# A change to a kernel

A Trainium2 kernel in Tile. Each change is traced through the code before it is run; then its result is given, and at the end why.

## The inputs

From the reference program:

~~~python
D_MODEL = 2048
BATCH = 1
SEQ = 256
DEPTH = 2
EXPAND = 2
D_INNER = EXPAND * D_MODEL
CONV_K = 4
EPS = 1e-6
LRU_WIDTH = D_INNER // 2
LRU_BLOCKS = 16
LRU_BLOCK = LRU_WIDTH // LRU_BLOCKS
LRU_C = 8.0
MLSTM_WIDTH = D_INNER - LRU_WIDTH
MLSTM_HEADS = 4
MLSTM_DV = MLSTM_WIDTH // MLSTM_HEADS
MLSTM_DQK = MLSTM_DV // 2
MLSTM_CHUNK = 64
MLSTM_GATE_IN = MLSTM_HEADS * (2 * MLSTM_DQK + MLSTM_DV)
EVEN_IN = LRU_WIDTH + MLSTM_WIDTH + D_INNER
SSD_HEADDIM = 64
SSD_HEADS = D_INNER // SSD_HEADDIM
SSD_GROUPS = 8
SSD_HPG = SSD_HEADS // SSD_GROUPS
SSD_STATE = 128
SSD_CHUNK = 128
SSD_CONV_DIM = D_INNER + 2 * SSD_GROUPS * SSD_STATE
SSD_IN = D_INNER + SSD_CONV_DIM + SSD_HEADS
N_EVEN = (DEPTH + 1) // 2
N_ODD = DEPTH // 2
HEAD_DIM = 128
ATTN_WIDTH = D_MODEL // 2
N_Q_HEADS = ATTN_WIDTH // HEAD_DIM
N_KV_HEADS = max(1, N_Q_HEADS // 4)
GQA_GROUP = N_Q_HEADS // N_KV_HEADS
KV_WIDTH = N_KV_HEADS * HEAD_DIM
WINDOW = 128
BLOCK = 128
GMLP_HEAD_DIM = 128
CHUNK = 128
def setup_inputs(seed=0):
    out = dict(first_inputs(seed))
    for name, value in second_inputs(seed + 1).items():
        if name != "x":
            out[name + "_2"] = value
    return out
def setup_inputs(seed=0):
    import zlib
    import numpy as np
    out = dict(_drawn_inputs(seed))
    spreads = {}
    factors = {'e_lru_ba': 8.0,
     'e_lru_bx': 8.0,
     'e_conv_m_b': 6.547,
     'e_m_norm': 3.795,
     'norm1_g_2': 3.575,
     'q_norm_g_2': 8.0,
     'k_norm_g_2': 8.0,
     'sink_2': 8.0,
     'sgu_ln_g_2': 8.0,
     'sgu_ln_b_2': 8.0,
     'b_s_2': 7.673,
     'attn_out_g_2': 5.511,
     'sgu_out_g_2': 6.337,
     'norm2_g_2': 5.491,
     'conv_b_2': 8.0}
    for name, (base, spread) in spreads.items():
        noise = np.random.default_rng([zlib.crc32(name.encode()), seed]).standard_normal(out[name].shape)
        drawn = base * np.exp(spread * noise) if base else spread * noise
        out[name] = __import__('jax').numpy.asarray(drawn.astype(out[name].dtype))
    for name, factor in factors.items():
        out[name] = (out[name] * factor).astype(out[name].dtype)
    return out
~~~

## The kernel

This version passes the check below. Parts that the changes do not touch are left out, as marked.

~~~python
from contextlib import ExitStack
import numpy as np
import concourse.bass as bass
import concourse.tile as tile
from concourse import mybir
from concourse._compat import with_exitstack
from concourse.masks import make_identity
F32 = mybir.dt.float32
F32R = mybir.dt.float32r
AF = mybir.ActivationFunctionType
ALU = mybir.AluOpType
AX = mybir.AxisListType
# ... lines 13 to 17 left out
_WIDTHS = [
    ("e_norm", 16), ("cmw", 64), ("cmb", 16), ("wif", 256), ("bif", 8), ("clw", 64), ("clb", 16),
    ("lba", 16), ("lbx", 16), ("lam", 16), ("mnorm", 16), ("o_norm", 16), ("cw", 192), ("cb", 48),
# ... lines 21 to 27 left out
COL = {}
# ... lines 29 to 33 left out
FIRST = COL["wif"][0]
# ... lines 35 to 37 left out
def tile_kernel(ctx: ExitStack, tc: tile.TileContext, d: dict, out, stop_after=None):
    nc = tc.nc
    V, A, G, PE = nc.vector, nc.scalar, nc.gpsimd, nc.tensor
# ... lines 41 to 44 left out
    g2p = ctx.enter_context(tc.tile_pool(name="g2p", bufs=26))
    smp = ctx.enter_context(tc.tile_pool(name="smp", bufs=2))
    psm = ctx.enter_context(tc.tile_pool(name="psm", bufs=2, space=bass.MemoryType.PSUM))
    psa = ctx.enter_context(tc.tile_pool(name="psa", bufs=4, space=bass.MemoryType.PSUM))
# ... lines 49 to 55 stand in the diff
    ones = const.tile([128, 256], F32, name="ones")
    V.memset(ones, 1.0)
    mhalf = const.tile([128, 8], F32, name="mhalf")
    V.memset(mhalf, -0.5)
    def col(name, i, n=1):
        o, w = COL[name]
        return pc[:, o + i : o + i + n]
    def kt(name, dtype=F32R):
        return ktp.tile([128, 4, 2, 256], dtype, tag="kt", name=name)
    def g2(shape, name, dtype=F32):
        return g2p.tile(shape, dtype, tag="g2", name=name)
# ... lines 67 to 69 left out
        return psa.tile(shape, F32, tag="aux", name=name)
    def main_ps():
        return psm.tile([128, 2, 512], F32, tag="mm", name="mm")
    def hi_lo(hi, lo, src):
# ... lines 74 to 88 stand in the diff
        for j in range(0, nk, per):
            h = hlp.tile([128, 1024], F32R, tag="h", name="h")
            l = hlp.tile([128, 1024], F32R, tag="l", name="l")
            hi_lo(h, l, raw[:, j * n : (j + per) * n])
            for i in range(per):
                yield h[:, i * n : i * n + n], l[:, i * n : i * n + n]
    def fm_stream(w, b, c0, nc_):
        for a in range(0, nc_, 2):
# ... lines 97 to 104 left out
            tick()
    def tm_stream(w, b, nu):
        for u in range(nu):
            raw = rawp.tile([128, 2048], F32, tag="raw", name="raw")
            nc.sync.dma_start(out=raw, in_=w[b, u])
            for j, (h, l) in enumerate(split(raw, 4, 512)):
# ... lines 111 to 117 stand in the diff
        for k, h, l in ks:
            x = part(xt, k)
            for f in range(2):
                fs = slice(f * 128, f * 128 + 128)
                PE.matmul(ps[:, f], h[:, fs], x.rearrange("p a t -> p (a t)"), start=(k == 0),
                          stop=False, skip_group_check=True)
                PE.matmul(ps[:, f, 0:256], l[:, fs], x[:, 0], start=False, stop=(k == nk - 1),
                          skip_group_check=True)
        return ps
    def fm_block(w, b, xt, c0=0, nc_=4):
        return fm_mul(fm_stream(w, b, c0, nc_), 4 * nc_, xt)
    def tm_mul(ks, nk, xt):
        ps = main_ps()
        for k, h, l in ks:
            x = part(xt, k)
            for n, (xi, w) in enumerate(((0, h), (0, l), (1, h))):
                for t in range(2):
                    PE.matmul(ps[:, t], x[:, xi, t * 128 : t * 128 + 128], w,
                              start=(k == 0 and n == 0), stop=(k == nk - 1 and n == 2))
        return ps
    def tm_block(w, b, xt, nu=4):
        return tm_mul(tm_stream(w, b, nu), 4 * nu, xt)
    def rsqrt_of(dst, src, scale):
        n = src.shape[-1]
        G.tensor_scalar(dst, src, scale, EPS, ALU.mult, ALU.add)
        G.tensor_tensor(out=dst, in0=dst, in1=mhalf[:, :n], op=ALU.pow)
    def square_sum(src, acc):
        junk = g2(list(src.shape), "junk")
        A.activation(out=junk, in_=src, func=AF.Square, accum_out=acc)
# ... lines 147 to 153 stand in the diff
                V.tensor_scalar(diag[:, t * 128 : t * 128 + 128], ident, self.r[:, t : t + 1], None,
                                ALU.mult)
            yield
            p = aux([128, 256], "rbp")
            PE.matmul(p, ones[:, 0:128], diag, start=True, stop=True)
# ... lines 159 to 175 stand in the diff
            if i:
                G.tensor_tensor(out=acc, in0=acc, in1=sq, op=ALU.add)
        def block(self, i):
            x = xres[:, 2 * i : 2 * i + 2]
            if self.final:
                self.squares(x, self.acc1, i)
                for f in range(2):
                    V.tensor_scalar(x[:, f], x[:, f], col(self.final, 2 * i + f), None, ALU.mult)
            self.squares(x, self.acc, i)
            if i % 2 == 0:
                self.xt[i // 2] = kt(f"xt{i // 2}")
            for f in range(2):
                g = col(self.gain, 2 * i + f)
                hi, lo = (self.xt[i // 2][:, 2 * (i % 2) + f, a] for a in range(2))
# ... lines 190 to 199 stand in the diff
                p = aux([128, 2], "nsp")
                for t in range(2):
                    for f in range(2):
                        PE.matmul(p[:, t : t + 1], acc[:, f, t * 128 : t * 128 + 128], ones[:, 0:1],
# ... lines 204 to 209 left out
            if self.final:
                ss1 = sums(self.acc1, "nsum1")
                rsqrt_of(s1.r, ss1, 1.0 / DM)
                G.tensor_tensor(out=ss, in0=ss, in1=s1.r, op=ALU.mult)
                G.tensor_tensor(out=ss, in0=ss, in1=s1.r, op=ALU.mult)
                rsqrt_of(s.r, ss, 1.0 / DM)
                G.tensor_tensor(out=s.r, in0=s.r, in1=s1.r, op=ALU.mult)
                yield from s.spread()
                yield from s1.spread()
                for i in range(4):
                    yield
                    x = xres[:, 4 * i : 4 * i + 4]
                    V.tensor_tensor(out=x, in0=x, in1=s1.wide(4), op=ALU.mult)
            else:
                rsqrt_of(s.r, ss, 1.0 / DM)
                yield from s.spread()
    def add_block(ps, i):
        x = xres[:, 2 * i : 2 * i + 2]
        for a in range(2):
            V.tensor_tensor(out=x, in0=x, in1=ps[:, :, a * 256 : a * 256 + 256], op=ALU.add)
    def project(w, xt, c0, nc_, after=None):
        for i in range(8):
            add_block(fm_block(w, i, xt, c0, nc_), i)
            if after is not None:
# ... lines 234 to 249 left out
    def evac(dst, ps, s):
        A.activation(out=dst, in_=ps[:, :, 256:512], func=AF.Copy)
        V.tensor_tensor(out=dst, in0=ps[:, :, 0:256], in1=dst, op=ALU.add)
        V.tensor_tensor(out=dst, in0=dst, in1=s.wide(2), op=ALU.mult)
    def causal_in(ps, s, name):
        u = g2([128, 2, 259], name)
        G.memset(u[:, :, 0:3], 0.0)
        evac(u[:, :, 3:259], ps, s)
        return u
    def causal_conv(u, wname, bname, f0, nf, name):
        o = g2([128, 2, 256], name)
        for f in range(2):
            w = lambda tap: col(wname, tap * nf + f0 + f)
            A.activation(out=o[:, f], in_=u[:, f, 3:259], func=AF.Identity,
                         scale=w(3), bias=col(bname, f0 + f))
            for tap in range(3):
                V.scalar_tensor_tensor(
                    out=o[:, f], in0=u[:, f, tap : tap + 256], scalar=w(tap), in1=o[:, f],
                    op0=ALU.mult, op1=ALU.add,
                )
        return o
    def log1p_exp(out, x, np_):
        e = g2([128, 256], "l1pe")[:np_, : x.shape[-1]]
        w = g2([128, 256], "l1pw")[:np_, : x.shape[-1]]
        A.activation(out=e, in_=x, func=AF.Exp)
        V.tensor_scalar(w, e, 1.0, None, ALU.add)
        A.activation(out=out, in_=w, func=AF.Ln)
        V.scalar_tensor_tensor(out=e, in0=w, scalar=-1.0, in1=e, op0=ALU.add, op1=ALU.subtract)
        V.reciprocal(w, w)
        V.tensor_tensor(out=e, in0=e, in1=w, op=ALU.mult)
        V.tensor_tensor(out=out, in0=out, in1=e, op=ALU.subtract)
    def layer_even(xt, s, nxt):
# ... lines 282 to 290 stand in the diff
            if i == 0:
                xms.append(kt(f"xmhl{j}"))
                xcs.append(kt(f"xmchl{j}"))
            xm, xc = xms[j], xcs[j]
            u = causal_in(ps, s, f"xm{j}")
# ... lines 296 to 299 left out
        def head_qk(j, i):
            dst, scale = ((qs, 1.0), (ks, 1.0 / 16.0))[i]
            ps = fm_block(d["e_qk"], 2 * j + i, [xcs[j]], 0, 1)
            o = g2([128, 2, 256], f"qk{i}{j}")
            A.activation(out=o, in_=ps[:, :, 256:512], func=AF.Copy, scale=scale)
            V.scalar_tensor_tensor(out=o, in0=ps[:, :, 0:256], scalar=scale, in1=o,
# ... lines 306 to 312 stand in the diff
                    "p (h t c) -> p h t c", h=2, t=2))
            pv = tm_block(d["e_vo"], 2 * j, [xms[j]], 1)
            for t in range(2):
                A.activation(out=vs[-1][:, j % 2, t], in_=pv[:, t], func=AF.Copy)
            po = tm_block(d["e_vo"], 2 * j + 1, [xms[j]], 1)
            o = [g2([128, 512], f"og{j}") for _ in range(2)]
            for t in range(2):
                A.activation(out=o[t], in_=po[:, t], func=AF.Sigmoid)
            og.append(o)
        def head_gates(j):
            v = vs[j // 2][:, j % 2]
            vt = [None, None]
            for q in range(2):
                yield
                vt[q] = g2([128, 2, 256], f"vt{j}")
                p = aux([128, 2, 256], "vtp")
                for f in range(2):
                    for t in range(2):
                        PE.transpose(
                            p[:, f, t * 128 : t * 128 + 128],
                            v[:, t, (2 * q + f) * 128 : (2 * q + f + 1) * 128], ident,
                        )
                V.tensor_copy(out=vt[q], in_=p)
            yield
            pg = aux([128, 2, 8], "pg")
            chunks = [(qs[j][:, 0], 2 * j), (qs[j][:, 1], 2 * j + 1), (ks[j][:, 0], 8 + 2 * j),
                      (ks[j][:, 1], 9 + 2 * j)]
            chunks += [(vt[f // 2][:, f % 2], 16 + 4 * j + f) for f in range(4)]
            for t in range(2):
                for n, (a, c_) in enumerate(chunks):
                    PE.matmul(pg[:, t], a[:, t * 128 : t * 128 + 128], wif[:, c_],
                              start=(n == 0 and t == 0), stop=(n == 7), skip_group_check=True)
            V.tensor_tensor(out=gsum, in0=gsum, in1=pg, op=ALU.add)
        hs = sm([128, 2, 4], "mhs", bufs=1)
        def core():
# ... lines 348 to 350 left out
            for i in range(2):
                for t in range(2):
                    PE.transpose(pr[0:4, i, t * 128 : t * 128 + 128], gsum[:, t, 4 * i : 4 * i + 4],
# ... lines 354 to 359 left out
            log1p_exp(gc, tmp, 4)
# ... lines 361 to 363 left out
            V.tensor_tensor_scan(out=gc, data0=on, data1=tmp, initial=0.0, op0=ALU.mult, op1=ALU.add)
            V.tensor_tensor(out=av, in0=ig, in1=gc, op=ALU.subtract)
            V.tensor_tensor_scan(out=mx, data0=on, data1=av, initial=0.0, op0=ALU.mult, op1=ALU.max)
            V.tensor_tensor(out=tmp, in0=gc, in1=mx, op=ALU.add)
# ... lines 368 to 371 left out
            for _ in range(4):
# ... lines 373 to 382 left out
            def weigh(h):
                q, k = qs[h], ks[h]
                pm = aux([128, 256], "pmb")
                PE.matmul(pm, sel[:, h], mx, start=True, stop=True)
                w = g2([128, 384], "mw")
                V.tensor_scalar(w[:, 0:256], pm, cols[:, 0, 0, h : h + 1], 0.0, ALU.subtract, ALU.max)
                V.tensor_scalar(w[:, 256:384], pm[:, 128:256], cols[:, 0, 1, h : h + 1], 0.0,
                                ALU.subtract, ALU.max)
                A.activation(out=w, in_=w, func=AF.Exp, scale=-1.0)
                for c0 in (0, 256):
                    G.affine_select(out=w[:, c0 : c0 + 128], in_=w[:, c0 : c0 + 128],
                                    pattern=[[1, 128]], compare_op=ALU.is_ge, fill=0.0, base=0,
                                    channel_multiplier=-1)
                sc = aux([128, 384], "msc")
                for c in range(2):
                    PE.matmul(sc[:, 0:256], k[:, c, 0:128], q[:, c], start=(c == 0), stop=(c == 1),
                              skip_group_check=True)
                for c in range(2):
                    PE.matmul(sc[:, 256:384], k[:, c, 128:256], q[:, c, 128:256], start=False,
                              stop=(c == 1), skip_group_check=True)
                V.tensor_tensor(out=w, in0=sc, in1=w, op=ALU.mult)
                return w
            def attend(h, w):
                v = vs[h // 2][:, h % 2]
                pd = aux([128, 2], "pd")
                for i, c0 in ((0, 0), (1, 128), (1, 256)):
                    PE.matmul(pd[:, i : i + 1], w[:, c0 : c0 + 128], ones[:, 0:1], start=(c0 == 0),
                              stop=(c0 != 128), skip_group_check=True)
                en = cols[:, 1, :, h]
                V.scalar_tensor_tensor(out=den[:, :, h], in0=pd, scalar=-1.0, in1=en,
                                       op0=ALU.mult, op1=ALU.max)
                V.tensor_tensor(out=den[:, :, h], in0=pd, in1=den[:, :, h], op=ALU.max)
                for t in range(2):
                    pn = aux([128, 512], "pnum")
                    if t == 0:
                        PE.matmul(pn, w[:, 0:128], v[:, 0], start=True, stop=True)
                    else:
                        PE.matmul(pn, w[:, 128:256], v[:, 0], start=True, stop=False)
                        PE.matmul(pn, w[:, 256:384], v[:, 1], start=False, stop=True)
                    square_sum(pn, msq[:, t, h : h + 1])
                    V.tensor_tensor(out=og[h][t], in0=pn, in1=og[h][t], op=ALU.mult)
            w = weigh(0)
            for h in range(4):
                yield
                nxt_w = weigh(h + 1) if h < 3 else None
                attend(h, w)
# ... lines 429 to 431 left out
            G.tensor_tensor(out=hs, in0=den, in1=den, op=ALU.mult)
            G.tensor_tensor(out=hs, in0=hs, in1=msq, op=ALU.mult)
            hf, df = (x.rearrange("p t h -> p (t h)") for x in (hs, den))
            rsqrt_of(hf, hf, 1.0 / 512.0)
# ... lines 436 to 447 stand in the diff
            nc.sync.dma_start(out=wg, in_=d["lru_w"][b])
# ... lines 449 to 455 stand in the diff
                gx = g2([128, 2, 256], "gx")
                for i, (g_, bn) in enumerate(((ga, "lba"), (gx, "lbx"))):
                    p = aux([128, 2, 256], "pgate")
                    for f in range(2):
                        PE.matmul(p[:, f], wg[:, i, f], xc[:, f], start=True, stop=True)
                    for f in range(2):
                        A.activation(out=g_[:, f], in_=p[:, f], func=AF.Sigmoid,
                                     bias=col(bn, 2 * b + f))
                for f in range(2):
                    V.tensor_scalar(ga[:, f], ga[:, f], c8[:, 2 * b + f : 2 * b + f + 1], None, ALU.mult)
# ... lines 466 to 471 left out
                V.scalar_tensor_tensor(out=th, in0=sq, scalar=1.0, in1=th, op0=ALU.add, op1=ALU.mult)
                A.activation(out=th, in_=th, func=AF.Sqrt)
                V.tensor_tensor(out=gx, in0=gx, in1=th, op=ALU.mult)
# ... lines 475 to 488 stand in the diff
            y = yl[b // 2][:, 2 * (b % 2) : 2 * (b % 2) + 2]
# ... lines 490 to 495 stand in the diff
                head_x(j + 1, i, head_in(j + 1, i))
                head_qk(j, i)
        prev = lru_x(0)
        head_qk(3, 0)
# ... lines 500 to 518 stand in the diff
                z = g2([128, 512], "zm")
                A.activation(out=z, in_=pz[:, t], func=AF.Silu, scale=s.of(t))
# ... lines 521 to 527 stand in the diff
        w_f, w_t, w_out = d["o_in_f"], d["o_in_t"], d["o_w_out"]
        bcs = []
        def state_in(b, ps=None):
            u = causal_in(ps or fm_block(w_f, 16 + b, xt), s, f"bc{b}")
            o = causal_conv(u, "cw", "cb", 32 + 2 * b, 48, f"bcc{b}")
            A.activation(out=o, in_=o, func=AF.Silu)
            bcs.append(o)
        first = [fm_block(w_f, 16 + b, xt) for b in range(2)]
        for b in range(2):
            state_in(b, first[b])
# ... lines 538 to 540 left out
        for j in range(2):
# ... lines 542 to 545 left out
            for k in range(8):
                kk = 8 * j + k
                x = part(xt, kk)
                hk, lk = (w[:, k].rearrange("p a b -> p (a b)") for w in (h, l))
                PE.matmul(pdt, hk, x.rearrange("p a t -> p (a t)"), start=(kk == 0), stop=False,
                          skip_group_check=True)
                PE.matmul(pdt[:, 0:256], lk, x[:, 0], start=False, stop=(kk == 15),
                          skip_group_check=True)
        dtt, csb = g2([128, 2, 256], "dtt"), g2([128, 256], "csb")
# ... lines 555 to 561 stand in the diff
        log1p_exp(cs, tmp, 128)
        V.scalar_tensor_tensor(out=dt, in0=dt, scalar=0.0, in1=cs, op0=ALU.max, op1=ALU.add)
        ea = sm([128, 1], "ea", bufs=1)
        A.activation(out=ea, in_=col("alog", 0), func=AF.Exp)
        V.tensor_scalar(tmp, dt, ea, -1.0, ALU.mult, ALU.mult)
        for c in range(2):
            sl = slice(c * 128, c * 128 + 128)
            V.tensor_tensor_scan(out=cs[:, sl], data0=ones[:, sl], data1=tmp[:, sl], initial=0.0,
                                 op0=ALU.mult, op1=ALU.add)
        csx = sm([128, 256], "csx", dtype=F32R, bufs=1)
        A.activation(out=csx, in_=cs, func=AF.Copy)
        V.tensor_tensor(out=csx[64:128], in0=cs[64:128], in1=csx[64:128].bitcast(F32), op=ALU.subtract)
        idd = sm([128, 64], "idd", dtype=F32R, bufs=1)
        V.tensor_tensor(out=idd, in0=ident[:, 0:64], in1=ident[:, 64:128], op=ALU.add)
# ... lines 576 to 580 left out
        def columns():
            for _ in range(5):
                yield
            pt = aux([128, 6, 64], "pdtt")
# ... lines 585 to 591 stand in the diff
            res = []
            for i in range(2):
                u = causal_in(fm_block(w_f, 2 * g + i, xt), s, f"xs{g}")
                xs = causal_conv(u, "cw", "cb", 4 * g + 2 * i, 48, f"xsc{g}")
                A.activation(out=xs, in_=xs, func=AF.Silu)
                res.append(xs)
# ... lines 598 to 609 stand in the diff
                    PE.transpose(p[:, f * 128 : f * 128 + 128],
                                 xs[f // 2][:, f % 2, t * 128 : t * 128 + 128], ident)
                V.tensor_tensor(out=e8(xdt[t]), in0=e8(p), in1=bc(dtT[:, t, hs_], 64), op=ALU.mult)
                V.tensor_tensor(out=e8(yy[t]), in0=e8(p), in1=bc(col("dskip", 8 * g, 8), 64),
# ... lines 614 to 624 left out
            for i in range(4):
                if i % 2 == 0:
                    yield
                dq = g2([128, 2, 2, 128], f"dd{g}_{i}")
# ... lines 629 to 647 left out
                dd.append(dq)
            yield
            for t in range(2):
# ... lines 651 to 654 left out
                              skip_group_check=True)
                V.tensor_tensor(out=yy[t], in0=yy[t], in1=p, op=ALU.add)
            p = aux([128, 512], "pyo")
# ... lines 658 to 696 stand in the diff
        project(w_out, ys[2], 6, 2, nxt.block)
    def rope_tables_for(g_row, cs_t, name):
        gb = sm([128, 128], "gb", bufs=1)
# ... lines 700 to 708 left out
    def head_norm_rope(src, nh, tables, t, r, r2, scale):
        cg, sg = tables
        n = nh * 128
        raw = g2([128, 512], "hraw")[:, :n]
        A.activation(out=raw, in_=src, func=AF.Copy)
        sq = g2([128, 512], "hsq")[:, :n]
        G.tensor_tensor(out=sq, in0=raw, in1=raw, op=ALU.mult)
        ms = sm([128, 4], "hms")[:, :nh]
        h3 = lambda a: a.rearrange("p (h c) -> p h c", h=nh)
        V.tensor_reduce(out=ms, in_=h3(sq), axis=AX.X, op=ALU.add)
        G.tensor_scalar(ms, ms, r2[:, t : t + 1], EPS, ALU.mult, ALU.add)
        G.tensor_tensor(out=ms, in0=ms, in1=mhalf[:, :nh], op=ALU.pow)
        G.tensor_scalar(ms, ms, r[:, t : t + 1], scale, ALU.mult, ALU.mult)
        V.tensor_tensor(out=h3(raw), in0=h3(raw), in1=bc(ms, 128), op=ALU.mult)
        for a, b in ((0, 64), (64, 0)):
            G.tensor_tensor(out=h3(sq)[:, :, a : a + 64], in0=h3(raw)[:, :, b : b + 64],
                            in1=sg[:, t, a : a + 64].unsqueeze(1).to_broadcast([128, nh, 64]),
                            op=ALU.mult)
        V.tensor_tensor(out=h3(raw), in0=h3(raw),
                        in1=cg[:, t].unsqueeze(1).to_broadcast([128, nh, 128]), op=ALU.mult)
        V.tensor_tensor(out=raw, in0=raw, in1=sq, op=ALU.add)
        return raw
# ... lines 731 to 735 left out
    def layer_mix(l, xt, s, nxt):
        w_in, w_o = d[f"w_in_{l}"], d[f"w_o_{l}"]
        L = f"_{l}"
# ... lines 739 to 741 left out
        tq = rope_tables_for(d["q_norm_g"][l], cs_t, "rq")
        lngb = [[g2([128, 512], f"ln{n}{i}") for i in range(2)] for n in "gb"]
        for n, tiles in zip("gb", lngb):
            for i in range(2):
                nc.sync.dma_start(
                    out=tiles[i],
                    in_=d[f"sgu_ln_{n}"][l, i * 512 : i * 512 + 512].partition_broadcast(128))
        wsT = [g2([128, 4, 128], f"wsT{q}") for q in range(2)]
        def spatial_weights():
            for q in range(2):
                wraw = g2([128, 4, 128], "wsraw")
                nc.sync.dma_start(out=wraw, in_=d["w_s"][l, :, 4 * q : 4 * q + 4])
                yield
                p = aux([128, 4, 128], "wsp")
# ... lines 756 to 762 stand in the diff
        at = at.rearrange("p a b c -> p (a b c)").rearrange("p (h t c) -> p h t c", h=2, t=2)
        ssa = sm([128, 2, 2], "ssa")
        def turn_k(raws):
            yield
            yield
# ... lines 768 to 775 stand in the diff
                for i in range(4):
                    PE.transpose(p[:, i], raws[t][:, i * 128 : i * 128 + 128], ident)
                for i in range(2):
# ... lines 779 to 786 stand in the diff
                sc = []
                for i in range(2):
                    z = g2([128, 2, 256], "s")
                    p = aux([128, 2, 256], "sp")
                    for e in range(2):
                        PE.matmul(p[:, e], qT[i][:, e, t * 128 : t * 128 + 128], kT[:, hk],
# ... lines 793 to 803 left out
                    sc.append(z)
# ... lines 805 to 808 left out
                for e in range(4):
                    z = sc[e // 2][:, e % 2]
                    A.activation(out=z, in_=z, func=AF.Exp, bias=m[:, e : e + 1],
# ... lines 812 to 819 stand in the diff
                    for e in range(4):
# ... lines 821 to 827 stand in the diff
                        PE.matmul(po[:, e], pT[kc][:, e], vv[:, kc, hk * 128 : hk * 128 + 128],
                                  start=(e == 0 and kc == 0), stop=(kc == 1), skip_group_check=True)
# ... lines 830 to 840 stand in the diff
            for hk in range(2):
# ... lines 842 to 860 stand in the diff
        raws = []
# ... lines 862 to 872 stand in the diff
            ps = tm_block(w_in, 5 + i, xt)
            for t in range(2):
                A.activation(out=vn[:, t, i * 512 : i * 512 + 512], in_=ps[:, t],
# ... lines 876 to 878 left out
        V.tensor_reduce(out=mu, in_=sv, axis=AX.X, op=ALU.add)
# ... lines 880 to 886 left out
        V.tensor_reduce(out=rv, in_=sv2, axis=AX.X, op=ALU.add)
        rsqrt_of(rv, rv, 1.0 / 1024.0)
        for t in range(2):
            for i in range(2):
                f = vn[:, t, i * 512 : i * 512 + 512]
# ... lines 892 to 898 stand in the diff
            for t in range(2):
                yield
                for q in range(2):
                    p = aux([128, 4, 128], "fp")
                    for h in range(4):
                        hh = 4 * q + h
                        PE.matmul(p[:, h], wsT[q][:, h], vn[:, t, hh * 128 : hh * 128 + 128],
                                  start=(h == 0), stop=True, skip_group_check=True)
# ... lines 907 to 914 stand in the diff
            zs = []
            for t in range(2):
# ... lines 917 to 923 stand in the diff
                square_sum(f, ssg[:, t, i : i + 1])
        rs = sm([128, 2], "rs")
        V.tensor_reduce(out=rs, in_=ssg, axis=AX.X, op=ALU.add)
        rsqrt_of(rs, rs, 1.0 / 1024.0)
        def sgu_out(i):
            for t in range(2):
# ... lines 930 to 942 stand in the diff
        w_up, w_down = d[f"w_up_{l}"], d[f"w_down_{l}"]
        L = f"_{l}"
        hts = []
        def half(b, ps):
            u = g2([128, 2, 258], "fu")
            G.memset(u[:, :, 0::257], 0.0)
            evac(u[:, :, 1:257], ps, s)
            o = g2([128, 2, 256], "fo")
            for f in range(2):
                w = lambda tap: col("fw" + L, tap * 88 + 2 * b + f)
                A.activation(out=o[:, f], in_=u[:, f, 1:257], func=AF.Identity,
                             scale=w(1), bias=col("fb" + L, 2 * b + f))
                for tap in (0, 2):
                    V.scalar_tensor_tensor(
                        out=o[:, f], in0=u[:, f, tap : tap + 256], scalar=w(tap), in1=o[:, f],
                        op0=ALU.mult, op1=ALU.add,
                    )
            return o
        def pair(b):
# ... lines 962 to 970 left out
            hts.append(h)
# ... lines 972 to 983 left out
    def store(i):
        nc.sync.dma_start(out=out[:, 2 * i : 2 * i + 2], in_=xres[:, 2 * i : 2 * i + 2])
    def done(stage):
        if stop_after != stage:
            return False
        drain()
        for i in range(8):
# ... lines 991 to 1019 stand in the diff
    k, n = w.shape
    return np.ascontiguousarray(
        w.reshape(k // 512, 4, 128, n // 256, 256).transpose(3, 0, 2, 1, 4)
# ... lines 1023 to 1028 left out
def pack(a):
# ... lines 1030 to 1036 left out
    for name, key in (
        ("e_norm", "e_norm"), ("clb", "e_conv_l_b"), ("lba", "e_lru_ba"), ("lbx", "e_lru_bx"),
        ("lam", "e_lru_lam"), ("cmb", "e_conv_m_b"), ("o_norm", "o_norm"), ("cb", "o_conv_b"),
# ... lines 1040 to 1049 left out
    put("bif", np.broadcast_to(a["e_b_if"], (128, 8)))
# ... lines 1051 to 1068 left out
def host_arrays(inputs):
    a = {k: np.asarray(v) for k, v in inputs.items()}
    res = {
        "pc": pack(a),
# ... lines 1073 to 1110 left out
def kernel(**inputs):
    from concourse.bass_utils import run_bass_kernel_spmd
# ... lines 1113 to 1116 left out
~~~

## The check

Each version is built for the chip and then run in the instruction-level simulator with its race detector on. The run must end, and the outputs must be finite and agree with the reference within bounds. A version can fail by a data race, a semaphore race, a deadlock, NaN or inf, wrong values, a read of memory that it has not written, or a refusal by the build. The simulator fills memory that was never written with NaN and refuses most reads of bytes that still belong to an earlier tile. Tile gives a tile its slot at its first write; tiles of one tag take their slots in the order in which the code first writes them, while other ready work may be reordered; a deadlock over slots is found when the kernel is built.

## Change 1, to the kernel above

~~~diff
--- before.py
+++ after.py
@@ -49,7 +49,7 @@
     pc = const.tile([128, NCOL], F32, name="pc")
     nc.sync.dma_start(out=pc[:, :FIRST], in_=d["pc"][:, :FIRST])
     xres = const.tile([128, 16, S], F32, name="xres")
-    for i in range(4):
+    def load_x(i):
         nc.sync.dma_start(out=xres[:, 4 * i : 4 * i + 4], in_=d["xT"][:, 4 * i : 4 * i + 4])
     ident = const.tile([128, 128], F32, name="ident")
     make_identity(nc, ident)
@@ -74,15 +74,30 @@
         A.activation(out=hi, in_=src, func=AF.Copy)
         V.tensor_tensor(out=lo, in0=src, in1=hi.bitcast(F32), op=ALU.subtract)
     tasks = []
+    class Task:
+        def __init__(self, steps):
+            self.steps, self.over = steps, False
+            tasks.append(self)
+        def step(self):
+            if not self.over and next(self.steps, tasks) is tasks:
+                self.over = True
+                tasks.remove(self)
+        def finish(self):
+            while not self.over:
+                self.step()
+    class Parts:
+        def __init__(self, n):
+            self.tiles, self.tasks = [None] * n, [None] * n
+        def make(self, i, steps):
+            self.tasks[i] = Task(self.run(i, steps))
+        def run(self, i, steps):
+            yield from steps
+            assert self.tiles[i] is not None
     def tick():
         for g in list(tasks):
-            if next(g, tasks) is tasks:
-                tasks.remove(g)
+            g.step()
     def drain():
         while tasks:
-            tick()
-    def ensure(ready):
-        while not ready():
             tick()
     def split(raw, nk, n):
         per = 1024 // n
@@ -111,7 +126,14 @@
                 yield 4 * u + j, h, l
             tick()
     def part(xt, k):
-        ensure(lambda: xt[k // 4] is not None)
+        if isinstance(xt, Norm):
+            while xt.n <= k:
+                xt.task.step()
+            xt = xt.xt
+        elif isinstance(xt, Parts):
+            if xt.tiles[k // 4] is None:
+                xt.tasks[k // 4].finish()
+            xt = xt.tiles
         return xt[k // 4][:, k % 4]
     def fm_mul(ks, nk, xt):
         ps = main_ps()
@@ -147,7 +169,10 @@
     class Scale:
         def __init__(self, name):
             self.r, self.rb = sm([128, 2], name + "r"), sm([128, 256], name + "rb")
-            self.ready = False
+            self.ready, self.task = False, None
+        def ensure(self):
+            while not self.ready:
+                self.task.step()
         def spread(self):
             diag = g2([128, 256], "diag")
             for t in range(2):
@@ -159,17 +184,17 @@
             V.tensor_copy(out=self.rb, in_=p)
             self.ready = True
         def wide(self, n):
-            ensure(lambda: self.ready)
+            self.ensure()
             return self.rb.unsqueeze(1).to_broadcast([128, n, 256])
         def of(self, t):
-            ensure(lambda: self.ready)
+            self.ensure()
             return self.r[:, t : t + 1]
     class Norm:
         def __init__(self, gain, final=None):
             self.gain, self.final = gain, final
             self.acc = g2([128, 2, 256], "nacc")
             self.acc1 = g2([128, 2, 256], "nacc1") if final else None
-            self.xt = [None] * 4
+            self.xt, self.n, self.task = [None] * 4, 0, None
         def squares(self, x, acc, i):
             sq = g2([128, 2, 256], "nsq") if i else acc
             A.activation(out=sq, in_=x, func=AF.Square)
@@ -190,10 +215,16 @@
                 A.activation(out=hi, in_=x[:, f], func=AF.Copy, scale=g)
                 V.scalar_tensor_tensor(out=lo, in0=x[:, f], scalar=g, in1=hi.bitcast(F32),
                                        op0=ALU.mult, op1=ALU.subtract)
-        def finish(self):
+            self.n = 2 * i + 2
+        def finish(self, before=()):
             s = Scale("n")
             s1 = Scale("f") if self.final else None
-            tasks.append(self.steps(s, s1))
+            def run():
+                yield from before
+                yield from self.steps(s, s1)
+            self.task = s.task = Task(run())
+            if s1:
+                s1.task = s.task
             return s
         def steps(self, s, s1):
             def sums(acc, name):
@@ -282,9 +313,7 @@
         w_f, w_t, w_out = d["e_in_f"], d["e_in_t"], d["e_w_out"]
         wif = pc[:, COL["wif"][0] : COL["wif"][0] + 256].rearrange("p (c g) -> p c g", g=8)
         gsum = sm([128, 2, 8], "gsum", bufs=1)
-        for t in range(2):
-            V.tensor_copy(out=gsum[:, t], in_=col("bif", 0, 8))
-        qs, ks, og, vs, xms, xcs = [], [], [], [], [], []
+        qs, ks, og, vs, xms, xcs, gates = [], [], [], [], [], [], []
         def head_in(j, i):
             return fm_block(w_f, 8 + 2 * j + i, xt)
         def head_x(j, i, ps):
@@ -306,7 +335,7 @@
                                    op0=ALU.mult, op1=ALU.add)
             dst.append(o)
             if i:
-                tasks.append(head_gates(j))
+                gates.append(Task(head_gates(j)))
         def head_vo(j):
             if j % 2 == 0:
                 vs.append(kt(f"v{j}", F32).rearrange("p a b c -> p (a b c)").rearrange(
@@ -436,12 +465,6 @@
             G.tensor_tensor(out=hf, in0=hf, in1=df, op=ALU.mult)
         c8 = sm([128, 16], "c8", bufs=1)
         t8 = sm([128, 16], "t8", bufs=1)
-        lam = col("lam", 0, 16)
-        V.scalar_tensor_tensor(out=t8, in0=lam, scalar=-1.0, in1=lam, op0=ALU.mult, op1=ALU.min)
-        log1p_exp(c8, t8, 128)
-        V.tensor_scalar(t8, lam, -1.0, 0.0, ALU.mult, ALU.max)
-        V.tensor_tensor(out=c8, in0=c8, in1=t8, op=ALU.add)
-        V.tensor_scalar(c8, c8, 8.0, None, ALU.mult)
         yl = [None] * 4
         def lru_x(b):
             wg = g2([128, 2, 2, 128], "wg")
@@ -449,7 +472,6 @@
             u = causal_in(fm_block(w_f, b, xt), s, f"xl{b}")
             xc = causal_conv(u, "clw", "clb", 2 * b, 16, f"xlc{b}")
             hh = g2([128, 2, 256], f"lh{b}")
-            over = []
             def steps():
                 yield
                 ga = g2([128, 2, 256], "ga")
@@ -475,14 +497,12 @@
                 for f in range(2):
                     V.tensor_tensor_scan(out=hh[:, f], data0=ga[:, f], data1=gx[:, f],
                                          initial=0.0, op0=ALU.mult, op1=ALU.add)
-                over.append(True)
-            tasks.append(steps())
-            return hh, over
-        def lru_z(b, hh, over):
+            return hh, Task(steps())
+        def lru_z(b, hh, task):
             zz = g2([128, 2, 256], f"zl{b}")
             evac(zz, fm_block(w_f, 16 + b, xt), s)
             A.activation(out=zz, in_=zz, func=AF.Silu)
-            ensure(lambda: over)
+            task.finish()
             V.tensor_tensor(out=zz, in0=zz, in1=hh, op=ALU.mult)
             if b % 2 == 0:
                 yl[b // 2] = kt(f"yl{b}")
@@ -490,6 +510,14 @@
             hi_lo(y[:, :, 0], y[:, :, 1], zz)
         for i, ps in enumerate([head_in(0, i) for i in range(2)]):
             head_x(0, i, ps)
+        for t in range(2):
+            V.tensor_copy(out=gsum[:, t], in_=col("bif", 0, 8))
+        lam = col("lam", 0, 16)
+        V.scalar_tensor_tensor(out=t8, in0=lam, scalar=-1.0, in1=lam, op0=ALU.mult, op1=ALU.min)
+        log1p_exp(c8, t8, 128)
+        V.tensor_scalar(t8, lam, -1.0, 0.0, ALU.mult, ALU.max)
+        V.tensor_tensor(out=c8, in0=c8, in1=t8, op=ALU.add)
+        V.tensor_scalar(c8, c8, 8.0, None, ALU.mult)
         for j in range(4):
             head_vo(j)
             for i in range(2 if j < 3 else 0):
@@ -500,19 +528,20 @@
         head_qk(3, 1)
         for b in range(8):
             if b == 1:
-                drain()
-                tasks.append(core())
+                for g in gates:
+                    g.finish()
+                core_task = Task(core())
             cur = lru_x(b + 1) if b < 7 else None
             lru_z(b, *prev)
             prev = cur
-        drain()
-        ym = [None] * 4
+        core_task.finish()
+        ym = Parts(4)
         def mix_m(j):
             yield
             y = kt(f"ym{j}")
             yield from to_feature(y, lambda t, f: og[j][t][:, f * 128 : f * 128 + 128],
                                   lambda f: col("mnorm", 4 * j + f))
-            ym[j] = y
+            ym.tiles[j] = y
         for j in range(4):
             pz = tm_block(w_t, j, xt)
             for t in range(2):
@@ -521,7 +550,7 @@
                 V.scalar_tensor_tensor(out=og[j][t], in0=og[j][t], scalar=hs[:, t, j : j + 1],
                                        in1=z, op0=ALU.mult, op1=ALU.mult)
         for i in range(4):
-            tasks.append(mix_m(i))
+            ym.make(i, mix_m(i))
         project(w_out, yl, 0, 4)
         project(w_out, ym, 4, 4, nxt.block)
     def layer_odd(xt, s, nxt):
@@ -555,7 +584,7 @@
         dt, tmp, cs = dtt[:, 0], dtt[:, 1], csb
         A.activation(out=dt, in_=pdt[:, 256:512], func=AF.Copy)
         V.tensor_tensor(out=dt, in0=pdt[:, 0:256], in1=dt, op=ALU.add)
-        ensure(lambda: s.ready)
+        s.ensure()
         V.tensor_tensor(out=dt, in0=dt, in1=s.rb, op=ALU.mult)
         V.tensor_scalar(dt, dt, col("dtb", 0), None, ALU.add)
         V.scalar_tensor_tensor(out=tmp, in0=dt, scalar=-1.0, in1=dt, op0=ALU.mult, op1=ALU.min)
@@ -585,7 +614,7 @@
             for i, (a, c) in enumerate(((dt, 0), (dt, 1), (cs, 0), (cs, 1), (tmp, 0), (tmp, 1))):
                 PE.transpose(pt[:, i], a[0:64, c * 128 : c * 128 + 128], ident[0:64, 0:64])
             V.tensor_copy(out=tt, in_=pt)
-        tasks.append(columns())
+        columns_task = Task(columns())
         for b in range(2, 8):
             state_in(b)
         def group_x(g):
@@ -598,12 +627,12 @@
             xss.append(res)
         def e8(a):
             return a.rearrange("p (e c) -> p e c", e=8)
-        def scan_steps(g, done):
+        def scan_steps(g, yy):
             hs_ = slice(8 * g, 8 * g + 8)
             xs = xss[g]
             yield
             xdt = [g2([128, 512], f"xdt{g}") for _ in range(2)]
-            yy = [g2([128, 512], f"yy{g}") for _ in range(2)]
+            yy += [g2([128, 512], f"yy{g}") for _ in range(2)]
             for t in range(2):
                 p = aux([128, 512], "xstp")
                 for f in range(4):
@@ -658,39 +687,39 @@
             PE.matmul(p, cb[:, 1], xdec, start=True, stop=True)
             V.tensor_tensor(out=e8(xdec), in0=e8(p), in1=bc(ecT[:, hs_], 64), op=ALU.mult)
             V.tensor_tensor(out=yy[1], in0=yy[1], in1=xdec, op=ALU.add)
-            done.append(yy)
-        def group_z(g, done):
+        def group_z(g, yy, task):
             pz = tm_block(w_t, g, xt)
             z = [g2([128, 512], f"z{g}") for _ in range(2)]
             ss = sm([128, 2], "gss")
             rg = sm([128, 2], "grg")
             for t in range(2):
                 A.activation(out=z[t], in_=pz[:, t], func=AF.Silu, scale=s.of(t))
-            ensure(lambda: done)
-            yy = done[0]
+            task.finish()
             for t in range(2):
                 V.tensor_tensor(out=yy[t], in0=yy[t], in1=z[t], op=ALU.mult)
                 square_sum(yy[t], ss[:, t : t + 1])
                 rsqrt_of(rg[:, t : t + 1], ss[:, t : t + 1], 1.0 / 512.0)
                 A.activation(out=yy[t], in_=yy[t], func=AF.Copy, scale=rg[:, t : t + 1])
-            tasks.append(turn_y(g, yy))
+            place, at = where[g]
+            ys[place].make(at, turn_y(g, yy))
         def turn_y(g, yy):
             yield
             y = kt(f"y{g}")
             yield from to_feature(y, lambda t, f: yy[t][:, f * 128 : f * 128 + 128],
                                   lambda f: col("gnorm", 4 * g + f))
             place, at = where[g]
-            ys[place][at] = y
+            ys[place].tiles[at] = y
         xss = []
-        ys = [[None] * 4, [None] * 2, [None] * 2]
+        ys = [Parts(4), Parts(2), Parts(2)]
         where = [(0, i) for i in range(4)] + [(1, 0), (1, 1), (2, 0), (2, 1)]
         group_x(0)
+        columns_task.finish()
         for g in range(8):
-            done = []
-            tasks.append(scan_steps(g, done))
+            yy = []
+            task = Task(scan_steps(g, yy))
             if g < 7:
                 group_x(g + 1)
-            group_z(g, done)
+            group_z(g, yy, task)
             if g == 4:
                 project(w_out, ys[0], 0, 4)
         project(w_out, ys[1], 4, 2)
@@ -756,7 +785,7 @@
                 for h in range(4):
                     PE.transpose(p[:, h], wraw[:, h], ident)
                 A.activation(out=wsT[q], in_=p, func=AF.Copy)
-        mix = [[None] * 2, [None] * 2]
+        mix = [Parts(2), Parts(2)]
         kT = g2([128, 2, 256], "kT")
         vv = g2([128, 2, 256], "vv")
         at = kt("at", F32)
@@ -768,8 +797,8 @@
             for t in range(2):
                 turn_heads(kT[:, :, t * 128 : t * 128 + 128], raws[t], 2)
         def attend(hk, raws):
-            for _ in range(3):
-                yield
+            yield
+            yield
             qT = [g2([128, 2, 256], f"qT{hk}") for _ in range(2)]
             for t in range(2):
                 p = aux([128, 4, 128], "hp")
@@ -779,8 +808,7 @@
                     A.activation(out=qT[i][:, :, t * 128 : t * 128 + 128], in_=p[:, 2 * i : 2 * i + 2],
                                  func=AF.Copy)
             sk = col("sink" + L, 4 * hk, 4)
-            for t in range(2):
-                yield
+            def weigh(t):
                 m = sm([128, 4], "am")
                 dn = sm([128, 4], "adn")
                 ek = sm([128, 4], "aek")
@@ -812,8 +840,8 @@
                                  accum_out=dn[:, e : e + 1])
                 V.tensor_tensor(out=dn, in0=dn, in1=ek, op=ALU.add)
                 V.reciprocal(dn, dn)
-                yield
-                yield
+                return sc, dn
+            def turned(sc):
                 pT = []
                 for kc in range(2):
                     p = aux([128, 4, 128], "ptp")
@@ -821,7 +849,8 @@
                         PE.transpose(p[:, e], sc[e // 2][:, e % 2, kc * 128 : kc * 128 + 128], ident)
                     pT.append(g2([128, 4, 128], "pT"))
                     V.tensor_copy(out=pT[kc], in_=p)
-                yield
+                return pT
+            def values(t, pT, dn):
                 po = aux([128, 4, 128], "po")
                 for e in range(4):
                     for kc in range(2):
@@ -830,11 +859,18 @@
                 V.tensor_tensor(out=at[:, hk, t].rearrange("p (h c) -> p h c", h=4), in0=po,
                                 in1=bc(dn, 128), op=ALU.mult)
                 square_sum(at[:, hk, t], ssa[:, t, hk : hk + 1])
-        def attention():
-            for hk in range(2):
-                while qraws[hk] is None:
+            for t in range(2):
+                yield
+                sc, dn = weigh(t)
+                yield
+                yield
+                pT = turned(sc)
+                yield
+                values(t, pT, dn)
+        def attention_out(tasks2):
+            for task in tasks2:
+                while not task.over:
                     yield
-                yield from attend(hk, qraws[hk])
             ra = sm([128, 2], "ra")
             V.tensor_reduce(out=ra, in_=ssa, axis=AX.X, op=ALU.add)
             rsqrt_of(ra, ra, 1.0 / 1024.0)
@@ -842,19 +878,17 @@
                 for t in range(2):
                     A.activation(out=at[:, hk, t], in_=at[:, hk, t], func=AF.Copy,
                                  scale=ra[:, t : t + 1])
-            yield
             for hk in range(2):
+                yield
                 m = kt(f"mix{hk}")
                 yield from to_feature(m, lambda t, f: at[:, hk, t, f * 128 : f * 128 + 128],
                                       lambda f: col("aog" + L, 4 * hk + f))
-                mix[0][hk] = m
-                yield
-        qraws = [None, None]
-        tasks.append(spatial_weights())
+                mix[0].tiles[hk] = m
+        Task(spatial_weights())
         ps = tm_block(w_in, 2, xt)
         ps_q = tm_block(w_in, 0, xt)
         r = s.r
-        ensure(lambda: s.ready)
+        s.ensure()
         r2 = sm([128, 2], "r2")
         G.tensor_tensor(out=r2, in0=r, in1=r, op=ALU.mult)
         G.tensor_scalar(r2, r2, 1.0 / 128.0, None, ALU.mult)
@@ -862,11 +896,13 @@
         for t in range(2):
             A.activation(out=vv[:, t], in_=ps[:, t, 256:512], func=AF.Copy, scale=r[:, t : t + 1])
             raws.append(head_norm_rope(ps[:, t, 0:256], 2, tk, t, r, r2, 1.0))
-        tasks.append(turn_k(raws))
-        tasks.append(attention())
+        Task(turn_k(raws))
+        heads = []
         for hk in range(2):
             ps = tm_block(w_in, 1, xt) if hk else ps_q
-            qraws[hk] = [head_norm_rope(ps[:, t], 4, tq, t, r, r2, 128.0 ** -0.5) for t in range(2)]
+            heads.append(Task(attend(hk, [head_norm_rope(ps[:, t], 4, tq, t, r, r2, 128.0 ** -0.5)
+                                          for t in range(2)])))
+        out_task = Task(attention_out(heads))
         vn = kt("vn", F32).rearrange("p a b c -> p (a b c)").rearrange("p (t c) -> p t c", t=2)
         sv = sm([128, 2, 2], "sv")
         for i in range(2):
@@ -892,7 +928,6 @@
                 V.scalar_tensor_tensor(out=f, in0=f, scalar=rv[:, t : t + 1], in1=lngb[0][i],
                                        op0=ALU.mult, op1=ALU.mult)
                 V.tensor_tensor(out=f, in0=f, in1=lngb[1][i], op=ALU.add)
-        gated = []
         def gate():
             yield
             yield
@@ -907,8 +942,7 @@
                     V.tensor_tensor(
                         out=vn[:, t, q * 512 : q * 512 + 512].rearrange("p (h c) -> p h c", h=4),
                         in0=p, in1=bc(col("bs" + L, 4 * q, 4), 128), op=ALU.add)
-            gated.append(True)
-        tasks.append(gate())
+        gate_task = Task(gate())
         ssg = sm([128, 2, 2], "ssg")
         for i in range(2):
             ps = tm_block(w_in, 3 + i, xt)
@@ -917,7 +951,7 @@
                 z = g2([128, 512], "gu")
                 A.activation(out=z, in_=ps[:, t], func=AF.Gelu_apprx_tanh, scale=r[:, t : t + 1])
                 zs.append(z)
-            ensure(lambda: gated)
+            gate_task.finish()
             for t in range(2):
                 f = vn[:, t, i * 512 : i * 512 + 512]
                 V.tensor_tensor(out=f, in0=f, in1=zs[t], op=ALU.mult)
@@ -930,13 +964,14 @@
                 f = vn[:, t, i * 512 : i * 512 + 512]
                 A.activation(out=f, in_=f, func=AF.Copy, scale=rs[:, t : t + 1])
             yield
-            yield
             m = kt(f"mix{2 + i}")
             yield from to_feature(m, lambda t, f: vn[:, t, (4 * i + f) * 128 : (4 * i + f + 1) * 128],
                                   lambda f: col("sog" + L, 4 * i + f))
-            mix[1][i] = m
+            mix[1].tiles[i] = m
         for i in range(2):
-            tasks.append(sgu_out(i))
+            mix[1].make(i, sgu_out(i))
+        for task in heads + [out_task]:
+            task.finish()
         project(w_o, mix[0], 0, 2)
         project(w_o, mix[1], 2, 2, nxt.block)
     def layer_ffn(l, xt, s, after):
@@ -991,29 +1026,33 @@
             store(i)
         return True
     n0 = Norm("e_norm")
-    for i in range(8):
-        n0.block(i)
-        if i == 3:
-            nc.sync.dma_start(out=pc[:, FIRST:], in_=d["pc"][:, FIRST:])
-    s = n0.finish()
+    def first():
+        for i in range(8):
+            if i % 2 == 0:
+                load_x(i // 2)
+            if i == 6:
+                nc.sync.dma_start(out=pc[:, FIRST:], in_=d["pc"][:, FIRST:])
+            n0.block(i)
+            yield
+    s = n0.finish(first())
     n1 = Norm("o_norm")
-    layer_even(n0.xt, s, n1)
+    layer_even(n0, s, n1)
     if done(0):
         return
     s = n1.finish()
     cur = Norm("n1_0", "fg")
-    layer_odd(n1.xt, s, cur)
+    layer_odd(n1, s, cur)
     if done(1):
         return
     for l in range(2):
         s = cur.finish()
         na = Norm(f"n2_{l}")
-        layer_mix(l, cur.xt, s, na)
+        layer_mix(l, cur, s, na)
         if done(2 + 2 * l):
             return
         s = na.finish()
         cur = Norm("n1_1") if l == 0 else None
-        layer_ffn(l, na.xt, s, cur.block if cur else store)
+        layer_ffn(l, na, s, cur.block if cur else store)
         if l == 0 and done(3):
             return
 def fm(w):
~~~

### Trace

1. The diff in order:
- xres loads become `load_x(i)`.
- `Task` and `Parts` replace bare generators, and `ensure` goes.
- `part` learns `Norm` and `Parts`; `Scale` and `Norm` get a `task`; `Norm.n` counts written slices.
- `layer_even`: the `gsum` seed and `c8` arithmetic move after `head_x(0, ..)`; both drains become targeted finishes; `ym` is a `Parts`.
- `layer_odd`: `s.ensure()`, `columns_task.finish()`, `yy` filled in place, `ys` as `Parts`.
- `layer_mix`: the two `attend` runs become separate tasks, then `attention_out`; `gate_task`, fewer yields.
- The driver: `first()` runs loads and blocks inside the n0 task.

2. n0 loads. `load_x(i // 2)` at i = 0, 2, 4, 6 writes slices 0-3, 4-7, 8-11, 12-15. Block 0 reads 0-1, block 1 reads 2-3, block 3 reads 6-7, block 7 reads 14-15. Each load is written before the block that reads it, so every read has its writer.

3. `part(n0, k)`: `while xt.n <= k: xt.task.step()`. At k=0, n=0; one step runs block 0 and gives n=2. At k=6, block 3 gives n=8. At k=14, block 7 gives n=16. Block 2m creates `xt[m]`, so `xt[k // 4]` exists. Later Norms reach n=16 through `project(..., nxt.block)`, and `finish` sets their task.

4. Could the second `pc` load come after a reader? It is written at i == 6, just before block 6. Blocks read `e_norm`, and `head_x(0, ..)` visibly belongs to `cmw`/`cmb`; all three stand before `wif` in `_WIDTHS`, where `FIRST` begins. `bif` and `lam` are read only after `[head_in(0, i) for i in range(2)]`, which forced k=15 and so i=6. The moved reads are covered.

5. Moved seeds: `gsum` is first added to in `head_gates`, created by `head_qk(j, 1)`, after the new place. `c8` is first read in the steps of `lru_x(0)`, later still. Both are initialised in time.

6. Re-entrancy: could a task step itself? `first()` calls `load_x` and `block`, which touch no task. `steps` calls `s1.wide(4)` after `yield from s1.spread()`, where `ready` is True, so `ensure` does not step. The stream generators call `tick`, but no printed task consumes a stream. An ended task is guarded by `if not self.over`.

7. `Scale.ensure` steps only its own task. `evac` in `head_x(0,0)` may come before readiness; the n0 task then emits sums, rsqrt and spread, and sets `ready`. `s.task = Task(run())` was set before, and s1 gets the same task. The final Norm multiplies xres in four further steps; `layer_mix` gives 28 ticks (seven `tm_block` of four) before `project(w_o, ...)`, well beyond the eight steps needed, hidden lines aside. So the xres scaling precedes the adds.

8. Removed drains. The first at b == 1 drained gates and the lru task. `core` reads `gsum`, `qs`, `ks`, `vs`, `og`; the four gate tasks are finished by name. The lru output is not read by core; `lru_z` calls `task.finish()` before reading `hh`. The last drain guarded `hs` and `og`; `core_task.finish()` covers both. Core gets about four ticks per b, so it ends early in any case.
Does the undrained lru task raise g2 pressure? lru_x(0) is followed by `head_qk(3,0)` and `(3,1)`, one tick each. Its first step reaches the printed `yield`, its second goes on. It is thus normally done before core, unless hidden lines yield again. Beside qs 4, ks 4, og 8 = 16 of 26, its few tiles leave room.

9. `ym`: `run` ends with an assert that `tiles[i]` is set, and `mix_m` sets `ym.tiles[j]`. `part` at k = 0..15 finishes `tasks[k // 4]`, all four made. `yl` stays a list filled by b = 0, 2, 4, 6.

10. `layer_odd`: `yy += [...]` mutates the caller's list, which `group_z` indexes only after `task.finish()`. `where` puts 4 in ys[0] and 2 in each other; the projects use 4, 2, 2. `project(ys[0])` at g=4 comes after makes 0..3. `scan_steps` reads the columns' outputs only after `columns_task.finish()`.

11. `layer_mix` order. Does `weigh` read `kT` before it is written? `turn_k` writes on step 3. `attend(0)` is created right after it with no tick between; its step 3 makes qT, step 4 runs `weigh(0)`. kT is thus written one tick earlier. `spatial_weights` is never finished by name, but has 20 ticks before `gate` is created, and a handful of steps.

12. Concurrent attends. Steps: 3 qT, 4 weigh(0), 6 turned, 7 values(0), 8 weigh(1), 10 turned, 11 values(1). hk1 is created four ticks after hk0. `smp` has two slots per tag where no `bufs=1` is passed, as for these. "adn": hk0's first is last read at tick 7; at tick 8, hk0 writes its second and hk1 its first: two live. hk1's first ends at tick 11, as does hk0's second; hk1's second comes at tick 12. Never three.

13. g2 during the overlap: lngb 4, wsT 2, kT and vv 2 make 8. At tick 8, hk0 has qT 2 and scores 2, hk1 the same. At tick 10, hk1 reaches qT 2, scores 2, pT 2 = 6, hk0 4. That is 18, plus a few temporaries, against 26. Tables are last needed by `head_norm_rope` of hk1, before the widest point. No exhaustion is visible.

14. kt: attention now ends around tick 11 of hk1, in `tm_block(w_in, 3)`, so mix0 and mix1 may be written while xt is live. Live: xt 4, at, vn, mix0, mix1 = 8. The bufs line is left out, yet `layer_even` already holds xt 4, xcs[j], xms[j+1], xcs[j+1], v0, v1 = 9 at j=2. So 8 fits wherever 9 did.

15. PSUM: two attends share `psa`, 4 slots. Each printed aux tile is written and evacuated within one step, so interleaving steps leaves none half-filled. Each bank's last reader is therefore traced in the same step as its writer.

16. Completion of `mix`. mix[0] has no tasks in its `Parts`, so `part` would fail on a None tile; but `heads` and then `out_task` are finished first. `attention_out` waits on `task.over`, true by then. mix[1] goes through `make`. `gate_task.finish()` precedes the vn products; `rs` is computed before `sgu_out` exists.

17. Engine legality: no new instruction kind or operand is added; the DMAs are the same. Whether left-out lines still use `ensure` or yield inside what became `weigh` cannot be seen.

18. Weighing: no fault follows from the printed lines. The riskiest new access is the concurrent attention, in slots and in kT; kT is closed by `turn_k`'s third step before `weigh`'s fourth, and "adn" by the four-tick offset. Left as doubt: a slot deadlock from unseen tiles. The forecast is a pass.

Verdict before the run: it passes the check (chance of passing: 85 in 100).

### Result

The version passed the check.

## Why change 1 passed

A near version read memory that it had not written, or went out of bounds:

~~~text
RuntimeError: Attempt to read data for sbuf tensor pc_79 (id: 6) accessed memory that's uninitialized
~~~

From that version to this one:

~~~diff
--- before.py
+++ after.py
@@ -314,6 +314,4 @@
         wif = pc[:, COL["wif"][0] : COL["wif"][0] + 256].rearrange("p (c g) -> p c g", g=8)
         gsum = sm([128, 2, 8], "gsum", bufs=1)
-        for t in range(2):
-            V.tensor_copy(out=gsum[:, t], in_=col("bif", 0, 8))
         qs, ks, og, vs, xms, xcs, gates = [], [], [], [], [], [], []
         def head_in(j, i):
@@ -468,10 +466,4 @@
         c8 = sm([128, 16], "c8", bufs=1)
         t8 = sm([128, 16], "t8", bufs=1)
-        lam = col("lam", 0, 16)
-        V.scalar_tensor_tensor(out=t8, in0=lam, scalar=-1.0, in1=lam, op0=ALU.mult, op1=ALU.min)
-        log1p_exp(c8, t8, 128)
-        V.tensor_scalar(t8, lam, -1.0, 0.0, ALU.mult, ALU.max)
-        V.tensor_tensor(out=c8, in0=c8, in1=t8, op=ALU.add)
-        V.tensor_scalar(c8, c8, 8.0, None, ALU.mult)
         yl = [None] * 4
         def lru_x(b):
@@ -519,4 +511,12 @@
         for i, ps in enumerate([head_in(0, i) for i in range(2)]):
             head_x(0, i, ps)
+        for t in range(2):
+            V.tensor_copy(out=gsum[:, t], in_=col("bif", 0, 8))
+        lam = col("lam", 0, 16)
+        V.scalar_tensor_tensor(out=t8, in0=lam, scalar=-1.0, in1=lam, op0=ALU.mult, op1=ALU.min)
+        log1p_exp(c8, t8, 128)
+        V.tensor_scalar(t8, lam, -1.0, 0.0, ALU.mult, ALU.max)
+        V.tensor_tensor(out=c8, in0=c8, in1=t8, op=ALU.add)
+        V.tensor_scalar(c8, c8, 8.0, None, ALU.mult)
         for j in range(4):
             head_vo(j)
~~~

The easiest place to break was the second part of `pc`. Its load now sits inside `first()`, under `if i == 6`, so it is traced only when the n0 task is stepped. Everything from `FIRST` on, `bif` and `lam` included, has no writer before that.

The near version kept `V.tensor_copy(out=gsum[:, t], in_=col("bif", 0, 8))` and the `lam` arithmetic where they stood in `layer_even`, ahead of any `part` call. They were traced before the DMA, so no dependency could point to it. The message is an uninitialized read of `pc_79`. It names no instruction; the pair is likely the `bif` copy, the first such read in code order, with the `lam` read the other candidate.

Here both blocks follow `[head_in(0, i) for i in range(2)]`. Each head multiplies through k = 15, and `while xt.n <= k: xt.task.step()` then forces `xt.n` to 16, past i = 6. `head_x(0, ..)` comes before the blocks, but the columns it presumably reads (its convolution call is left out), `cmw` and `cmb`, stand before `wif`, in the part loaded at the start. `gsum` is still seeded before `head_gates` adds to it, and `c8` before `lru_x(0)`.

The deciding rule, from the code and the message: a read must be traced after the write that fills its bytes.

On a chip. No chip run of this version is shown, and a pass in the simulator leaves that open.

The trace in hindsight. The forecast was right. Steps 4 and 5 decided it: the load at i == 6 is forced by k = 15 before `bif` and `lam` are read. Step 8 is false on the task left at b == 1: of lru_x(0) it says "It is thus normally done before core, unless hidden lines yield again". `lru_z(0, *prev)` at b = 0 calls `task.finish()`, so that task is always over. Step 4 says that `head_x(0, ..)` "visibly belongs to `cmw`/`cmb`", but its convolution call is in left-out lines, so this is an inference from names. The pass settles, for the build and simulator, the slot doubts of steps 13, 14 and 18 and the left-out lines of step 17. Steps 4, 7, 8, 13, 14 and 17 leaned partly on left-out lines.

To carry over. When a load is moved into a lazily stepped generator, list every reader of the loaded columns and check that a call forcing the generator past the load is traced before each one.
